# A change to a kernel

A Trainium2 kernel in raw Bass. Each change is traced through the code before it is run; then its result is given, and at the end why.

## The inputs

From the reference program:

~~~python
D_MODEL = 1024
BATCH = 1
SEQ = 512
DEPTH = 1
RWKV_HEADS = 8
RWKV_HEAD_DIM = 64
RWKV_DIM = RWKV_HEADS * RWKV_HEAD_DIM
RWKV_W_LORA = 64
RWKV_A_LORA = 64
RWKV_G_LORA = 128
RWKV_GN_EPS = 64e-5
MLA_HEADS = 8
MLA_Q_LORA = 256
MLA_KV_LORA = 128
MLA_NOPE_DIM = 64
MLA_ROPE_DIM = 32
MLA_V_DIM = 64
MLA_DIM = MLA_HEADS * MLA_V_DIM
ROPE_BASE = 10000.0
DIFF_HEADS = 4
DIFF_QK_DIM = 64
DIFF_V_DIM = 2 * DIFF_QK_DIM
DIFF_DIM = DIFF_HEADS * DIFF_V_DIM
REL_BUCKETS = 32
REL_MAX_DISTANCE = 128
D_FF = 2816
CONV_WIDTH = 3
N_BRANCHES = 3
Q_BLOCK = 128
NORM_EPS = 1e-6
RWKV_COLS = 3 * RWKV_DIM + RWKV_W_LORA + RWKV_A_LORA + RWKV_G_LORA
MLA_COLS = MLA_Q_LORA + MLA_KV_LORA + MLA_ROPE_DIM
DIFF_COLS = 2 * (DIFF_HEADS * 2 * DIFF_QK_DIM) + DIFF_DIM
GATE_COLS = N_BRANCHES * D_MODEL
IN_COLS = RWKV_COLS + MLA_COLS + DIFF_COLS + GATE_COLS
IN_SPLITS = (RWKV_COLS, RWKV_COLS + MLA_COLS, RWKV_COLS + MLA_COLS + DIFF_COLS)
DEPTH_2 = 2
HEAD_DIM = 64
NSA_HEADS = 8
def setup_inputs(seed=0):
    out = dict(first_inputs(seed))
    for name, value in second_inputs(seed + 1).items():
        if name != "x":
            out[name + "_2"] = value
    return out
def setup_inputs(seed=0):
    import zlib
    import numpy as np
    out = dict(_drawn_inputs(seed))
    spreads = {}
    factors = {'b_gate': 2.701,
     'rwkv_w2': 42.75,
     'rwkv_a0': 5.14,
     'rwkv_k_k': 21.028,
     'rwkv_k_a': 3.632,
     'rwkv_ln_w': 15.892,
     'rwkv_ln_b': 42.897,
     'mla_q_norm': 8.0,
     'mla_kv_norm': 8.0,
     'diff_subln': 12.096,
     'ffn_conv_b': 12.802,
     'cmp_pe_2': 8.0,
     'gm_ln_g_2': 4.086,
     'gm_ln_b_2': 4.77,
     'gm_bs_2': 3.224,
     'norm_ffn': 5.568}
    for name, (base, spread) in spreads.items():
        noise = np.random.default_rng([zlib.crc32(name.encode()), seed]).standard_normal(out[name].shape)
        drawn = base * np.exp(spread * noise) if base else spread * noise
        out[name] = jnp.asarray(drawn.astype(out[name].dtype))
    for name, factor in factors.items():
        out[name] = (out[name] * factor).astype(out[name].dtype)
    return out
~~~

## The kernel

This version passes the check below. Parts that the changes do not touch are left out, as marked.

~~~python
import math
from contextlib import ExitStack
from itertools import chain
import numpy as np
import concourse.bass as bass
from concourse import mybir
F32 = mybir.dt.float32
F32R = mybir.dt.float32r
BF16 = mybir.dt.bfloat16
I32 = mybir.dt.int32
ALU = mybir.AluOpType
ACT = mybir.ActivationFunctionType
AX = mybir.AxisListType.X
MUL, ADD, SUB, MAX = ALU.mult, ALU.add, ALU.subtract, ALU.max
T = 512
# ... lines 16 to 18 left out
NST = 5
NWS = 3
HID = 11
def c128(start):
    return np.arange(start, start + 128)
def const_table():
    p = np.arange(128)
    i64 = np.arange(64)
# ... lines 27 to 76 left out
class Queued:
    def activation(self, *a, **kw):
        return lambda eng: eng.activation(*a, **kw)
    def tensor_tensor(self, *a, **kw):
        return lambda eng: eng.tensor_tensor(*a, **kw)
    def tensor_scalar(self, *a, **kw):
        return lambda eng: eng.tensor_scalar(*a, **kw)
    def scalar_tensor_tensor(self, *a, **kw):
        return lambda eng: eng.scalar_tensor_tensor(*a, **kw)
    def tensor_reduce(self, *a, **kw):
        return lambda eng: eng.tensor_reduce(*a, **kw)
    def reciprocal(self, *a, **kw):
        return lambda eng: eng.reciprocal(*a, **kw)
    def memset(self, *a, **kw):
        return lambda eng: eng.memset(*a, **kw)
    def tensor_copy(self, *a, **kw):
        return lambda eng: eng.tensor_copy(*a, **kw)
    def tensor_tensor_scan(self, *a, **kw):
        return lambda eng: eng.tensor_tensor_scan(*a, **kw)
# ... lines 96 to 99 left out
QUEUED = Queued()
class Prog:
# ... lines 102 to 112 left out
    def semaphore(self, name):
        return self.ctx.enter_context(self.nc.semaphore(name))
    def wait(self, e, toks):
        for tok in toks:
            if tok is None:
                continue
            if isinstance(tok, list):
                self.wait(e, tok)
                continue
            sem, v = tok
            if self.seen[e].get(id(sem), 0) < v:
                self.seen[e][id(sem)] = v
                self.q[e].append(lambda eng, sem=sem, v=v: eng.wait_ge(sem, v))
    def emit(self, e, toks, fn, inc=True):
        self.wait(e, toks)
        fn = fn(QUEUED)
        if inc:
            self.n[e] += 1
            sem = self.sem[e]
            self.q[e].append(lambda eng: fn(eng).then_inc(sem, 1))
            return (sem, self.n[e])
        self.q[e].append(fn)
    def now(self, e):
        return (self.sem[e], self.n[e])
    def act(self, fn, *toks, alone=False):
        return self.emit("act", [None if alone else self.now("act"), *toks], fn)
    def dve(self, fn, *toks, alone=False):
        return self.emit("dve", [None if alone else self.now("dve"), *toks], fn)
    def pool(self, fn, *toks, alone=False):
        return self.emit("pool", [None if alone else self.now("pool"), *toks], fn)
    def pe(self, fn, *toks, inc=False):
        return self.emit("pe", toks, fn, inc)
    def load(self, out, src, *toks, e="sp"):
        sem = self.semaphore(f"d{len(self.loads)}")
        self.wait(e, toks)
        self.q[e].append(lambda eng: eng.dma_start(out, src).then_inc(sem, 16))
        self.loads.append((sem, 16))
        return (sem, 16)
    def barrier(self):
        toks = [self.now(x) for x in ("pe", "act", "dve", "pool")]
        for e in ("pe", "act", "dve", "pool"):
            self.wait(e, toks)
        return toks
    def bank(self):
        b = self.banks.pop(0)
        return Bank(self, b)
class Bank:
# ... lines 160 to 162 left out
    def mm(self, out, lhsT, rhs, start, stop, *toks, inc=False):
        toks = list(toks)
        if self.first:
            toks.append(self.k.bank_free[self.b])
            self.first = False
        return self.k.pe(lambda e: e.matmul(out, lhsT, rhs, start=start, stop=stop, skip_group_check=True), *toks, inc=inc)
    def tr(self, out, in_, ident, *toks, inc=False):
        toks = list(toks)
# ... lines 171 to 174 left out
    def free(self, *toks):
        self.k.bank_free[self.b] = list(toks)
        self.k.banks.append(self.b)
class Weights:
    def __init__(self, k, plan, stage, wh, wl):
        self.k, self.plan = k, plan
        self.stage, self.wh, self.wl = stage, wh, wl
        self.specs = []
        self.raw = []
# ... lines 184 to 186 left out
        self.dsem = [k.semaphore(f"w{i}") for i in range(NST)]
        self.stage_free = [[] for _ in range(NST)]
        self.split_free = [[] for _ in range(NWS)]
        self.ready = {}
# ... lines 191 to 193 left out
    def _need(self, n):
        k = self.k
        total = len(self.plan) if self.plan is not None else n + 1
        while self.split < total:
            m = self.split
            while self.loaded < total and self.stage_free[self.loaded % NST] is not None:
                j = self.loaded
                s = j % NST
                k.wait("sp", self.stage_free[s])
                self.stage_free[s] = None
                self._load(j, self.dsem[s], self.stage[s])
                self.loaded += 1
            landed = (self.dsem[m % NST], 16 * (m // NST + 1))
# ... lines 207 to 211 left out
            else:
# ... lines 213 to 218 left out
                self.ready[m] = (w, b)
            self.split += 1
        assert self.split > n
    def _load(self, n, sem, dst):
        self.k.q["sp"].append(lambda eng: eng.dma_start(dst, self.k.wdram[n]).then_inc(sem, 16))
    def block(self, spec, raw=False):
        i = len(self.specs)
        self.specs.append(spec)
        n, j = divmod(i, 8)
        if j == 0:
            self.raw.append(raw)
            self._need(n)
        assert self.raw[n] == raw
        self.cur = n
        w, tok = self.ready[n]
        cols = slice(j * 128, j * 128 + 128)
        if raw:
            return self.stage[n % NST][:, cols], tok
        return self.wh[w][:, cols], self.wl[w][:, cols], tok
    def wide(self, spec, n512=True):
        assert len(self.specs) % 4 == 0
        name, idx, rows, cols = spec
        for j in range(4):
            h, l, tok = self.block((name, idx, rows, cols[j * 128:(j + 1) * 128]))
            if j == 0:
                h0, l0 = h, l
# ... lines 245 to 250 stand in the diff
            self.stage_free[n % NST] = [tok]
        else:
            self.split_free[self.ready[n][0]] = [tok]
    def last(self):
        return len(self.specs) % 8 == 0
    def pad(self):
        while len(self.specs) % 8:
            self.specs.append(None)
class Arena:
    def __init__(self, base, at, cols):
        self.base, self.at, self.end = base, at, cols
    def t(self, cols):
        a = self.at
        self.at += cols
        assert self.at <= self.end, (self.at, self.end)
        return self.base[:, a:a + cols]
    def ts(self, n, cols):
        return [self.t(cols) for _ in range(n)]
def fe(spec_cols, name, idx, kt, mt_rows=None):
    return [(name, idx, c128(k * 128) if mt_rows is None else mt_rows[k * 128:(k + 1) * 128], spec_cols) for k in range(kt)]
class Net:
    def __init__(self, k, W, mem):
        self.k, self.W, self.m = k, W, mem
        self.kc, self.vec = mem["kc"], mem["vec"]
        self.X = [mem["X"][:, t * T:(t + 1) * T] for t in range(8)]
        self.HH = [mem["HH"][:, t * T:(t + 1) * T] for t in range(8)]
        self.HL = [mem["HL"][:, t * T:(t + 1) * T] for t in range(8)]
        self.AH = [mem["AH"][:, t * T:(t + 1) * T] for t in range(12)]
        self.AL = [mem["AL"][:, t * T:(t + 1) * T] for t in range(12)]
    def C(self, name, a=0, b=None):
        at, n = self.m["koff"][name]
        return self.kc[:, at + a:at + (n if b is None else b)]
    def V(self, name, i):
        at, n = self.m["voff"][name]
        assert i < n
        return self.vec[:, at + i:at + i + 1]
    def linear(self, specs, hi, lo, ready):
        W, k = self.W, self.k
        b = k.bank()
        for i, s in enumerate(specs):
            wh, wl, tok = W.block(s)
            end = i == len(specs) - 1
            b.mm(b.ap, wh, hi[i], i == 0, False, tok, ready[i] if isinstance(ready, list) else ready)
            b.mm(b.ap, wh, lo[i], False, False)
            last = b.mm(b.ap, wl, hi[i], False, end, inc=end or W.last())
            if W.last():
                W.used(last)
        return b, last
# ... lines 299 to 308 left out
    def _sums_mm(self, stop):
        s, k = self.ss, self.k
        sq, tok, i = s["held"]
        s["pe"][i % 2] = s["b"].mm(s["b"].ap, self.C("ones"), sq, i == 0, stop, tok, inc=True)
    def sums_add(self, x, tok):
# ... lines 314 to 316 left out
        sq = s["tmp"][i % 2]
# ... lines 318 to 333 left out
    def norm_split(self, src, gain, rs, tmp, hi, lo, tok, shift=None):
        k = self.k
        pe = k.now("pe")
        n, used, out, held = len(tmp), {}, [], None
# ... lines 338 to 359 left out
    def softmax_factor(self, st, tok, gate=None):
# ... lines 361 to 377 left out
    def turn(self, P, nk, PT, tok, pt_free, rows=128):
        k = self.k
        b = k.bank()
        for kt in range(nk):
            last = b.tr(b.ap[0:rows, kt * 128:(kt + 1) * 128], P[:, kt * 128:kt * 128 + rows], self.C("ident"), tok, inc=kt == nk - 1)
        a = k.act(lambda e: e.activation(PT[0:rows, 0:nk * 128], b.ap[0:rows, 0:nk * 128], ACT.Copy), last, pt_free, alone=True)
        b.free(a)
        return a, last
    def ffn(self, up, down, act_tile, resid, ready):
        k, W = self.k, self.W
        for half in range(2):
            done_before = k.now("pe")
            ready2 = []
            for j in range(HID):
                g = half * HID + j
                bg, tg = self.linear(fe(c128(g * 128), *up, 8), self.HH, self.HL, ready)
                bv, tv = self.linear(fe(c128(DFF + g * 128), *up, 8), self.HH, self.HL, ready)
                f, tok = act_tile(g, bg, tg, bv, tv)
                ready2.append(self.split(f, self.AH[j], self.AL[j], tok, done_before))
            if half:
                self.sums_start()
            for m in range(8):
                specs = [(down[0], down[1], c128((half * HID + j) * 128), c128(m * 128)) for j in range(HID)]
                b, t = self.linear(specs, self.AH, self.AL, ready2)
                r = resid(m, b, t)
                b.free(r)
# ... lines 404 to 618 stand in the diff
    a = k.act(lambda e: e.activation(x, src_bank.ap[:, 0:n], ACT.Copy, scale=scale), tok, k.now("dve"), k.now("pe"))
    src_bank.free(a)
    b = k.bank()
    t = b.mm(b.ap[:, 0:n], perm, x, True, True, a, inc=True)
    v = k.dve(lambda e: e.tensor_tensor(tmp, b.ap[:, 0:n], tab_s, MUL), t)
    b.free(v)
    k.dve(lambda e: e.tensor_tensor(x, x, tab_c, MUL), a, t)
    if out is None:
        return None
    return k.dve(lambda e: e.tensor_tensor(out, x, tmp, ADD), k.now("pe"), k.now("act"))
def mla(net, A, oM, ready):
    k, W, C, V = net.k, net.W, net.C, net.V
    m = net.m
    base = 1792
    cosT, sinT = A.ts(2, 512)
    ang, tmp, t2, kr, tr = m["nrm"][1:6]
    posi = tmp.bitcast(I32)
    tp = k.load(posi, k.dram["pos"].partition_broadcast(128), e="pool")
    k.dve(lambda e: e.tensor_copy(ang, posi), tp)
    k.dve(lambda e: e.tensor_scalar(ang, ang, C("invf"), None, MUL))
    PI2 = [6.28125, 0.0019350051879882812, 3.0198e-07]
    PI2[2] = 2 * math.pi - PI2[0] - PI2[1]
    kf, ki = t2, tmp.bitcast(I32)
    for out, shift in ((sinT, 0.0), (cosT, math.pi / 2)):
        k.dve(lambda e, shift=shift: e.tensor_scalar(kf, ang, 1.0 / (2 * math.pi), shift / (2 * math.pi), MUL, ADD), k.now("act"))
# ... lines 644 to 652 left out
    tcs = k.dve(lambda e: e.tensor_scalar(sinT, sinT, C("sgn1"), None, MUL), a)
    cq, ckv = A.ts(2, 512), A.t(512)
    for i, dst in enumerate(cq + [ckv]):
# ... lines 656 to 668 left out
    scale = 96 ** -0.5
# ... lines 670 to 675 left out
    for t2_ in range(2):
# ... lines 677 to 679 left out
        for r in range(4):
            rows = slice(32 * r, 32 * r + 32)
# ... lines 682 to 702 left out
    def s2(it):
        j, n = it["n"] % NB, (it["i"] + 1) * 128
        P = it["P"] = Pb[j][:, 0:n]
# ... lines 706 to 709 left out
        it["t2"] = k.dve(lambda e: e.tensor_scalar(P, P, f, None, MUL))
# ... lines 711 to 728 left out
def wide(net, specs, hi, lo, dst, tok, evac=None):
    k, W = net.k, net.W
    banks = [k.bank() for _ in range(4)]
    for i, s in enumerate(specs):
        wh, wl, tw = W.wide(s)
        end = i == len(specs) - 1
        for tb in range(4):
# ... lines 736 to 741 left out
    for tb in range(4):
# ... lines 743 to 752 left out
def rel_bias(net, A, bias):
    k = net.k
    NC = 1280
# ... lines 756 to 784 left out
def diff(net, A, oD, bias, ready):
    k, W, C, V = net.k, net.W, net.C, net.V
# ... lines 787 to 800 left out
    for i, dst in enumerate(qT + kT):
# ... lines 802 to 808 left out
    on, sq = net.m["nrm"][2:4]
    pf, ptf = [None] * NB, [None] * NB
    items = [dict(h=h, i=i, n=4 * h + i) for h in range(4) for i in range(4)]
    def s1(it):
        h, i = it["h"], it["i"]
        it["b"], it["t"] = [], []
        for mp in range(2):
            rows = slice(64 * mp, 64 * mp + 64)
# ... lines 817 to 819 left out
    def s2(it):
# ... lines 821 to 827 left out
        for mp in range(2):
            P = Pb[2 * j + mp][:, 0:n]
# ... lines 830 to 836 left out
        it["t2"] = k.dve(lambda e: e.scalar_tensor_tensor(P0, P1, f1, P0, MUL, ADD))
# ... lines 838 to 859 left out
def merge_first(net, A, oAll, ready):
    k, W, C, V = net.k, net.W, net.C, net.V
    base = 1792 + 416 + 1536
    rdy = [net.split(oAll[j], net.AH[j], net.AL[j]) for j in range(12)]
    mg = A.ts(8, 512)
    gt, tm = net.m["nrm"][3:5], net.m["nrm"][5]
    n = 0
    for m in range(8):
        for br, nm in enumerate(("w_branch_rwkv", "w_branch_mla", "w_branch_diff")):
            b, t = net.linear(fe(c128(base + br * 1024 + m * 128), "w_in", (0,), 8), net.HH, net.HL, ready)
            g = gt[n % 2]
            n += 1
            a = k.act(lambda e, b=b, g=g, i=br * 8 + m: e.activation(g, b.ap, ACT.Sigmoid, bias=V("b_gate", i)), t, k.now("dve"))
            b.free(a)
            b, t = net.linear(fe(c128(m * 128), nm, (0,), 4), net.AH[4 * br:4 * br + 4], net.AL[4 * br:4 * br + 4], rdy[4 * br:4 * br + 4])
            dst = mg[m] if br == 0 else tm
            v = k.dve(lambda e, b=b, g=g, dst=dst: e.tensor_tensor(dst, g, b.ap, MUL), t, a)
            b.free(v)
            if br:
                k.dve(lambda e, m=m: e.tensor_tensor(mg[m], mg[m], tm, ADD))
    project_back(net, mg, "w_o", (0,), lambda m, b: (lambda e: e.tensor_tensor(net.X[m], b.ap, net.X[m], ADD)))
def project_back(net, mg, name, idx, into):
    k = net.k
    pe = k.now("pe")
    rdy = [net.split(mg[m], net.HH[m], net.HL[m], k.now("dve"), pe) for m in range(8)]
    net.sums_start()
    for m in range(8):
        b, t = net.linear(fe(c128(m * 128), name, idx, 8), net.HH, net.HL, rdy)
        v = k.dve(into(m, b), t)
# ... lines 889 to 895 stand in the diff
    for x in X:
        net.sums_add(x, k.boot)
    t = net.sums_end(D, 1e-6, nrm[2])
    ready = net.norm_split(X, lambda i: V("norm_mix", i), nrm[2], nrm[3:6], net.HH, net.HL, t)
# ... lines 900 to 908 stand in the diff
        for _ in g:
            pass
    k.barrier()
    for _ in diff(net, net.m["arena"](8 * T), o[4:8], bias, ready):
        pass
    k.barrier()
# ... lines 915 to 920 stand in the diff
    t = net.sums_end(D, 1e-6, nrm[2])
    ready = net.norm_split(X, lambda i: V("norm_ffn", i), nrm[2], nrm[3:6], net.HH, net.HL, t)
    u = [A.t(514) for _ in range(4)]
    cv = [A.t(512) for _ in range(4)]
    for x in u:
        k.dve(lambda e, x=x: e.memset(x[:, 0:2], 0.0))
    def act_tile(g, bg, tg, bv, tv):
        par = 2 * (g % 2)
        vs = []
        for j, (b, t, col) in enumerate(((bg, tg, g), (bv, tv, 22 + g))):
            x, y = u[par + j], cv[par + j]
            k.act(lambda e: e.activation(x[:, 2:514], b.ap, ACT.Copy), t, k.now("dve"), alone=True)
            a = k.act(lambda e: e.activation(y, b.ap, ACT.Identity, scale=V("cw2", col), bias=V("cb", col)), alone=True)
            b.free(a)
            k.dve(lambda e: e.scalar_tensor_tensor(y, x[:, 1:513], V("cw1", col), y, MUL, ADD), a, alone=True)
            vs.append(k.dve(lambda e: e.scalar_tensor_tensor(y, x[:, 0:512], V("cw0", col), y, MUL, ADD)))
        f = cv[par]
        a2 = k.act(lambda e: e.activation(f, f, ACT.Silu), vs[0], alone=True)
        return f, k.dve(lambda e: e.tensor_tensor(f, f, cv[par + 1], MUL), a2)
    net.ffn(("ffn_w_up", (0,)), ("ffn_w_down", (0,)), act_tile,
            lambda m, b, t: k.dve(lambda e: e.tensor_tensor(X[m], b.ap, X[m], ADD), t), ready)
    final_norm(net, "norm_final")
    net.sums_start()
    for x in X:
        net.sums_add(x, k.now("dve"))
def final_norm(net, gain):
    k, V, X = net.k, net.V, net.X
    rs = net.m["nrm"][2]
# ... lines 949 to 963 stand in the diff
    b.free(v)
    for sub in range(3):
        ga, _ = net.m["voff"][f"g{l}{sub}"]
        k.dve(lambda e, sub=sub, ga=ga: e.scalar_tensor_tensor(
            mod[:, 72 + 8 * sub:80 + 8 * sub], mod[:, 24 * sub + 8:24 * sub + 16], 1.0, net.vec[:, ga:ga + 8], ADD, MUL))
        if sub != 1:
            v = k.dve(lambda e, sub=sub: e.tensor_scalar(mod[:, 24 * sub + 16:24 * sub + 24], mod[:, 24 * sub + 16:24 * sub + 24], 0.5, None, MUL))
def adanorm(net, mod, sub):
    k, X, nrm = net.k, net.X, net.m["nrm"]
    t = net.sums_end(D, 1e-6, nrm[2])
    return net.norm_split(X, lambda i: mod[:, 72 + 8 * sub + i:73 + 8 * sub + i], nrm[2], nrm[3:6], net.HH, net.HL, t,
                          shift=lambda i: mod[:, 24 * sub + i:24 * sub + i + 1])
def swiglu(net, l, sub, which):
    k, X = net.k, net.X
    mod = net.m["mod"][l]
    k.barrier()
    ready = adanorm(net, mod, sub)
    f = net.m["arena_a"]().ts(3, 512)
    def act_tile(g, bg, tg, bv, tv):
        y = f[g % 3]
        a = k.act(lambda e: e.activation(y, bg.ap, ACT.Silu), tg, k.now("dve"), alone=True)
        bg.free(a)
        v = k.dve(lambda e: e.tensor_tensor(y, y, bv.ap, MUL), a, tv, alone=True)
# ... lines 987 to 991 left out
def mixer(net, l):
    k, W, C, V, X = net.k, net.W, net.C, net.V, net.X
# ... lines 994 to 996 left out
    A = net.m["arena"]()
# ... lines 998 to 1004 left out
    ready = adanorm(net, mod, 1)
    k.wait("dve", [trope])
# ... lines 1007 to 1016 left out
    for dst, j in ((ks, 2), (kw, 4)):
        b, t = lin(c128(kv + j * 128))
        rope(net, cos2, sin2, C("perm64"), b, t, x, dst, tmp)
    for dst, j in ((kc, 0), (vc, 1)):
# ... lines 1021 to 1031 left out
    for j, src in ((0, kc), (1, vc)):
# ... lines 1033 to 1038 left out
        for g in range(2):
            rows = slice(64 * g, 64 * g + 64)
# ... lines 1041 to 1063 left out
    def s1(it):
        h, i = it["h"], it["i"]
        rows = slice(64 * (h // 4), 64 * (h // 4) + 64)
# ... lines 1067 to 1073 left out
    def s2(it):
        h, i, part = it["h"], it["i"], it["part"]
        j = it["n"] % NB
        n = 31 if part == 0 else (i + 1) * 128
        P = it["P"] = Pb[j][:, 0:max(n, 32)]
        it["te"] = net.softmax_exp(it["b"].ap[:, 0:n], P[:, 0:n], st[j], it["t"], pf[j])
        it["b"].free(it["te"])
    def s2b(it):
        h, i, part = it["h"], it["i"], it["part"]
        P = it["P"] if part else it["P"][:, 0:31]
        f = net.softmax_factor(st[it["n"] % NB], it["te"], gate=Vs[i][:, 256 + 3 * h + part:257 + 3 * h + part])
        if part == 0 and i == 0:
            it["t2"] = k.dve(lambda e: e.scalar_tensor_tensor(P, P, f, C("cmpmul", 0, 31), MUL, MUL))
        else:
            it["t2"] = k.dve(lambda e: e.tensor_scalar(P, P, f, None, MUL))
    def s3(it):
        j = it["n"] % NB
        it["PT"] = PTb[j]
        nk, rows = (1, 31) if it["part"] == 0 else (it["i"] + 1, 128)
        it["t3"], pf[j] = net.turn(it["P"], nk, it["PT"], it["t2"], ptf[j], rows=rows)
    obank = [None]
    def s4(it):
        h, i, part = it["h"], it["i"], it["part"]
# ... lines 1097 to 1113 left out
    for n, _ in enumerate(net.pipeline(items, [s1, s2, s2b, s3, s4], OFFSETS)):
        if n % 3 == 2:
            next(side, None)
    for _ in side:
# ... lines 1118 to 1125 left out
    for m in range(8):
        for br, (pn, rows) in enumerate((("proj_a_2", prow), ("proj_b_2", None))):
# ... lines 1128 to 1133 left out
            dst = mg[m] if br == 0 else tm
# ... lines 1135 to 1140 left out
def gmlp(net, l, A, lin, yT, ready, ug, vg, gw):
    k, W, C = net.k, net.W, net.C
# ... lines 1143 to 1163 left out
    st, sq = A.t(8), nrm[4]
    for tb in range(4):
# ... lines 1166 to 1172 left out
        k.dve(lambda e, tb=tb: e.scalar_tensor_tensor(vg[tb], vg[tb], st[:, 5:6], lng, MUL, MUL), tln)
        k.dve(lambda e, tb=tb: e.tensor_tensor(vg[tb], vg[tb], lnb, ADD))
# ... lines 1175 to 1178 left out
    for i in range(4):
        b = k.bank()
        for p in range(2):
            g = 2 * i + p
            for n in range(4):
                t = b.mm(b.ap[64 * p:64 * p + 64, n * 128:(n + 1) * 128], vg[n][:, 64 * g:64 * g + 64], gw[:, 128 * g:128 * g + 128],
                         True, True, v, inc=(p == 1 and n == 3))
# ... lines 1186 to 1200 left out
def build(nc, ctx, plan, drams, psum_names):
    k = Prog(nc, ctx)
    k.dram = drams
# ... lines 1204 to 1212 left out
    koff, kn = offsets(kinds)
# ... lines 1214 to 1218 left out
    mem["X"] = sb("X", 8 * T)
    mem["HH"], mem["HL"] = sb("HH", 8 * T, F32R), sb("HL", 8 * T, F32R)
    mem["nrm_all"] = sb("nrm", 6 * T)
    mem["nrm"] = [mem["nrm_all"][:, t * T:(t + 1) * T] for t in range(6)]
    stage = [sb(f"st{i}", 1024) for i in range(NST)]
# ... lines 1224 to 1231 left out
    a_at = top - 2 * 12 * T * 4
    mem["AH"] = sb("AH", 12 * T, F32R, at=a_at)
    mem["AL"] = sb("AL", 12 * T, F32R, at=a_at + 12 * T * 4)
    m_at = top - 2 * 3 * T * 4
    MH, ML = sb("MH", 3 * T, F32R, at=m_at), sb("ML", 3 * T, F32R, at=m_at + 3 * T * 4)
    mem["MH"] = [MH[:, i * T:(i + 1) * T] for i in range(3)]
    mem["ML"] = [ML[:, i * T:(i + 1) * T] for i in range(3)]
    mem["arena"] = lambda at=0: Arena(big, at, ncols)
    mem["arena_a"] = lambda at=0: Arena(big, at, ncols - 2 * 12 * T)
    mem["arena_m"] = lambda at=0: Arena(big, at, ncols - 2 * 3 * T)
    k.psum = [ctx.enter_context(nc.psum_tensor(f"ps{i}_{psum_names}", [128, T], F32))[:, :] for i in range(8)]
    W = Weights(k, plan, stage, wh, wl)
    net = Net(k, W, mem)
    boot = [k.load(mem["kc"], drams["kc"]), k.load(mem["vec"], drams["vec"])]
    for i in range(8):
        boot.append(k.load(net.X[i], drams["xT"][i]))
    for e in ("act", "dve", "pe"):
        k.wait(e, boot)
    k.act(lambda e: e.activation(mem["identb"], net.C("ident"), ACT.Copy))
    k.act(lambda e: e.activation(mem["causalb"], net.C("causal"), ACT.Copy))
    k.boot = k.act(lambda e: e.activation(mem["cmpb"], net.C("cmpadd"), ACT.Copy))
    for e in ("pe", "dve"):
        k.wait(e, [k.boot])
# ... lines 1255 to 1261 stand in the diff
    for i in range(8):
        outs.append(k.load(drams["out"][i], net.X[i], done))
    k.wait("sp", outs)
    return k, W
def const_sizes():
    return [(n, a.shape[1]) for n, a in const_table()[0].items()]
def program(nc, drams, plan, tag):
    with ExitStack() as ctx:
        k, W = build(nc, ctx, plan, drams, tag)
        if plan is None:
            return W
        assert len(plan) == len(W.raw)
        block = ctx.enter_context(nc.Block())
# ... lines 1275 to 1279 left out
        block.sync(play("sp"))
        block.scalar(play("act"))
        block.vector(play("dve"))
        block.gpsimd(play("pool"))
        block.tensor(play("pe"))
    return W
def pack_weights(specs, inputs):
    n = (len(specs) + 7) // 8
    out = np.zeros((n, 128, 8, 128), np.float32)
    for i, s in enumerate(specs):
        if s is None:
            continue
        name, idx, rows, cols = s
# ... lines 1293 to 1323 left out
def kernel(**inputs):
# ... lines 1325 to 1332 left out
    W = program(dry, declare(dry, arrays), None, "dry")
# ... lines 1334 to 1339 left out
~~~

## The check

Each version is built for the chip and then run in the instruction-level simulator with its race detector on. The run must end, and the outputs must be finite and agree with the reference within bounds. A version can fail by a data race, a semaphore race, a deadlock, NaN or inf, wrong values, a read of memory that it has not written, or a refusal by the build. The simulator fills memory that was never written with NaN and refuses most reads of bytes that still belong to an earlier tile. The race detector takes semaphore waits and drains, with what follows from them, as order. Queue order serves between TensorE's matmuls and transposes, except in the row-tile case below; on another engine it does not order a compute instruction's write after an earlier compute instruction's read, whatever the distance. It also counts as data races, when nothing orders them, two engines on one PSUM bank and 32-partition quadrant, reads included; two matmuls from different row tiles of one tiling mode into one bank and quadrant; and two Pool instructions in which different Q7 cores both read or both write the same 16 partitions, the cores being counted from each operand's start partition. A wait on an engine's compute instruction covers its earlier compute instructions. Most reads of SBUF or PSUM bytes last written under another tensor's name are refused, padding included.

## Change 1, to the kernel above

~~~diff
--- before.py
+++ after.py
@@ -245,6 +245,11 @@
         w = self.ready[self.cur][0]
         o = (len(self.specs) % 8 or 8) * 128 - 512
         return self.wh[w][:, o:o + 512], self.wl[w][:, o:o + 512], tok
+    def slab(self, name, idx, row, col):
+        assert self.last()
+        for j in range(8):
+            _, tok = self.block((name, idx, c128(row), c128(col + 128 * j)), raw=True)
+        return self.stage[self.cur % NST], tok
     def used(self, tok):
         n = self.cur
         if self.raw[n]:
@@ -404,215 +409,238 @@
                 if half:
                     self.sums_add(self.X[m], r)
             self.finish_slab()
-def rwkv(net, A, oR, ready):
+def rwkv(net, A, B, oR, ready):
     k, W, C, V = net.k, net.W, net.C, net.V
     EH = math.exp(-0.5)
-    w2a2, g2 = A.t(512), A.t(512)
+    w2a2, g2, wa, gs = A.ts(4, 512)
     tw = k.load(w2a2, k.dram["w2a2"], e="pool")
     tg = k.load(g2, k.dram["g2"], e="pool")
-    raw = A.ts(2, 513)
-    z = k.dve(lambda e: e.memset(raw[0][:, 0:1], 0.0))
-    z = k.dve(lambda e: e.memset(raw[1][:, 0:1], 0.0))
-    nraw = [0]
-    def proj(col_tile, out, *toks):
-        b, t = net.linear(fe(c128(col_tile * 128), "w_in", (0,), 8), net.HH, net.HL, ready)
-        r = raw[nraw[0] % 2]
-        nraw[0] += 1
-        a = k.act(lambda e: e.activation(r[:, 1:513], b.ap, ACT.Copy), t, k.now("dve"))
-        b.free(a)
-        k.dve(lambda e: e.tensor_tensor(out, r[:, 0:512], r[:, 1:513], SUB), a, *toks)
-        return k.dve(lambda e: e.scalar_tensor_tensor(out, out, V("mu", col_tile), r[:, 1:513], MUL, ADD))
-    wa, gs = A.t(512), A.t(512)
-    t = proj(12, wa)
-    twa = k.act(lambda e: e.activation(wa[0:64, :], wa[0:64, :], ACT.Tanh), t)
-    t = proj(13, gs)
-    tgs = k.act(lambda e: e.activation(gs, gs, ACT.Sigmoid), t)
-    rt, kt_, vt = A.t(512), A.t(512), A.t(512)
+    raw = B.ts(2, 513)
+    for r in raw:
+        k.dve(lambda e, r=r: e.memset(r[:, 0:1], 0.0))
     names = ["ld", "L", "c", "ci", "cp", "a", "kk", "kn", "sq", "bb", "At", "Bt", "Kt", "Rt", "bon", "G", "Bk", "Kk"]
-    s = {n: A.t(512) for n in names}
-    s.update(NT=s["ld"], X=s["L"], XT=s["cp"], Gm=s["a"], NTm=s["bb"], AKT=s["ci"], RBT=s["kk"], RKT=s["kn"],
-             Vk=rt, Ak=kt_, U0=s["Bt"], W1T=s["Kt"], y=s["At"])
-    S, U = A.t(64), A.t(64)
+    HT, NC = 256, 4
     def v3(a):
-        return a.rearrange("p (c t) -> p c t", c=8)
+        return a.rearrange("p (c t) -> p c t", c=NC)
     def bc(m):
-        return m.unsqueeze(1).to_broadcast([128, 8, 64])
-    def pairs(b, lhsT, rhs, *toks, rhs_fixed=None):
-        for p in range(2):
-            rows = slice(64 * p, 64 * p + 64)
-            for c in range(8):
-                cc = slice(64 * c, 64 * c + 64)
-                r = rhs_fixed[rows, :] if rhs_fixed is not None else rhs[rows, cc]
-                last = b.mm(b.ap[rows, cc], lhsT[rows, cc], r, True, True, *toks, inc=(p == 1 and c == 7))
-        return last
-    def copy_out(b, dst, tok):
-        a = k.act(lambda e: e.activation(dst, b.ap, ACT.Copy), tok, k.now("pe"), k.now("dve"))
-        b.free(a)
-        return a
-    def masked(b, dst, mask, tok):
-        v = k.dve(lambda e: e.tensor_tensor(v3(dst), v3(b.ap), bc(C(mask)), MUL), tok, k.now("pe"), k.now("act"))
-        b.free(v)
-        return v
-    for hp in range(4):
-        pe0 = k.now("pe")
-        yield
-        proj(hp, rt, pe0, k.now("act"))
-        yield
-        proj(4 + hp, kt_, pe0, k.now("act"))
-        yield
-        proj(8 + hp, vt, pe0, k.now("act"))
-        yield
-        hc = slice(hp * 128, hp * 128 + 128)
-        b = k.bank()
-        t = b.mm(b.ap, w2a2[0:64, hc], wa[0:64, :], True, True, tw, twa, inc=True)
-        a = k.act(lambda e: e.activation(s["ld"], b.ap, ACT.Sigmoid, bias=V("w0", hp)), t, k.now("dve"))
-        b.free(a)
-        b2 = k.bank()
-        t = b2.mm(b2.ap, w2a2[64:128, hc], wa[64:128, :], True, True, inc=True)
-        ta = k.act(lambda e: e.activation(s["a"], b2.ap, ACT.Sigmoid, bias=V("a0", hp)), t)
-        b2.free(ta)
-        b3 = k.bank()
-        t = b3.mm(b3.ap, g2[:, hc], gs, True, True, tg, tgs, inc=True)
-        copy_out(b3, s["G"], t)
-        yield
-        k.dve(lambda e: e.tensor_scalar(s["ld"], s["ld"], -EH, None, MUL), a)
-        k.dve(lambda e: e.tensor_tensor_scan(s["L"], C("reset"), s["ld"], 0.0, MUL, ADD))
-        t = k.dve(lambda e: e.tensor_tensor(s["cp"], s["L"], s["ld"], SUB), k.now("pe"))
-        k.act(lambda e: e.activation(s["c"], s["L"], ACT.Exp), t)
-        k.act(lambda e: e.activation(s["ci"], s["L"], ACT.Exp, scale=-1.0))
-        tc = k.act(lambda e: e.activation(s["cp"], s["cp"], ACT.Exp))
-        t = k.dve(lambda e: e.tensor_scalar(s["kk"], kt_, V("k_k", hp), None, MUL))
-        a = k.act(lambda e: e.activation(s["sq"], s["kk"], ACT.Square), t)
-        b = k.bank()
-        t = b.mm(b.ap, C("bones"), s["sq"], True, True, a, inc=True)
-        yield
-        a = k.act(lambda e: e.activation(s["sq"], b.ap, ACT.Sqrt), t)
-        b.free(a)
-        k.dve(lambda e: e.tensor_scalar(s["sq"], s["sq"], 1e-12, None, MAX), a)
-        k.dve(lambda e: e.reciprocal(s["sq"], s["sq"]))
-        k.dve(lambda e: e.tensor_tensor(s["kk"], s["kk"], s["sq"], MUL))
-        k.dve(lambda e: e.tensor_scalar(s["kn"], s["a"], 1.0, V("k_a", hp), SUB, MUL), ta)
-        k.dve(lambda e: e.scalar_tensor_tensor(s["kn"], s["kn"], 1.0, kt_, ADD, MUL))
-        k.dve(lambda e: e.tensor_tensor(s["bb"], s["kk"], s["a"], MUL))
-        k.dve(lambda e: e.tensor_tensor(s["At"], s["cp"], s["kk"], MUL), tc)
-        k.dve(lambda e: e.tensor_tensor(s["Bt"], s["bb"], s["ci"], MUL))
-        k.dve(lambda e: e.tensor_tensor(s["Kt"], s["kn"], s["ci"], MUL))
-        t = k.dve(lambda e: e.tensor_tensor(s["Rt"], s["c"], rt, MUL))
-        tb = k.dve(lambda e: e.scalar_tensor_tensor(s["sq"], rt, V("r_k", hp), s["kn"], MUL, MUL))
-        b = k.bank()
-        t1 = pairs(b, s["Bt"], s["At"], t)
-        masked(b, s["NT"], "su", t1)
-        yield
-        b = k.bank()
-        t1 = pairs(b, s["At"], s["Bt"])
-        k.dve(lambda e: e.tensor_tensor(v3(s["X"]), v3(b.ap), bc(C("l1")), MUL), t1)
-        b.free(k.now("dve"))
-        k.dve(lambda e: e.tensor_tensor(v3(s["X"]), bc(C("i64")), v3(s["X"]), SUB))
-        k.dve(lambda e: e.tensor_tensor(v3(s["XT"]), v3(s["NT"]), bc(C("u1")), MUL))
-        tx = k.dve(lambda e: e.tensor_tensor(v3(s["XT"]), bc(C("i64")), v3(s["XT"]), SUB))
-        b = k.bank()
-        t1 = pairs(b, s["Kt"], s["At"])
-        masked(b, s["AKT"], "su", t1)
-        yield
-        b = k.bank()
-        t1 = pairs(b, s["Bt"], s["Rt"])
-        masked(b, s["RBT"], "sue", t1)
-        yield
-        b = k.bank()
-        t1 = pairs(b, s["Kt"], s["Rt"])
-        masked(b, s["RKT"], "sue", t1)
-        yield
-        b = k.bank()
-        t1 = b.mm(b.ap, C("bones"), s["sq"], True, True, tb, inc=True)
-        k.dve(lambda e: e.tensor_tensor(s["bon"], b.ap, vt, MUL), t1)
-        b.free(k.now("dve"))
-        b = k.bank()
-        t1 = pairs(b, vt, None, rhs_fixed=C("i64"))
-        copy_out(b, s["Vk"], t1)
-        yield
-        b = k.bank()
-        t1 = pairs(b, s["At"], None, rhs_fixed=C("i64"))
-        copy_out(b, s["Ak"], t1)
-        yield
-        pe1 = k.now("pe")
-        cC = v3(s["c"])[:, :, 63:64].to_broadcast([128, 8, 64])
-        k.dve(lambda e: e.tensor_tensor(v3(s["Bt"]), v3(s["Bt"]), cC, MUL), pe1)
-        t = k.dve(lambda e: e.tensor_tensor(v3(s["Kt"]), v3(s["Kt"]), cC, MUL))
-        b = k.bank()
-        t1 = pairs(b, s["Bt"], None, t, rhs_fixed=C("i64"))
-        copy_out(b, s["Bk"], t1)
-        yield
-        b = k.bank()
-        t1 = pairs(b, s["Kt"], None, rhs_fixed=C("i64"))
-        copy_out(b, s["Kk"], t1)
-        yield
-        for m in (2, 4, 8, 16, 32):
-            t = k.dve(lambda e, m=m: e.tensor_tensor(v3(s["NTm"]), v3(s["NT"]), bc(C(f"u{m}")), MUL), k.now("pe"))
-            b = k.bank()
-            t1 = pairs(b, s["NTm"], s["X"], t, tx)
-            a = copy_out(b, s["Gm"], t1)
-            yield
-            b1 = k.bank()
-            t1 = pairs(b1, s["Gm"], s["XT"], a)
-            if m < 32:
-                b2 = k.bank()
-                t2 = pairs(b2, s["XT"], s["Gm"])
-                k.dve(lambda e, b2=b2: e.tensor_tensor(s["X"], s["X"], b2.ap, SUB), t2)
-                b2.free(k.now("dve"))
-            tx = k.dve(lambda e, b1=b1: e.tensor_tensor(s["XT"], s["XT"], b1.ap, SUB), t1, k.now("pe"))
-            b1.free(tx)
-            yield
-        b = k.bank()
-        t1 = pairs(b, s["AKT"], s["Vk"], k.now("act"), k.now("dve"))
-        a = copy_out(b, s["U0"], t1)
-        yield
-        b = k.bank()
-        t1 = pairs(b, s["XT"], s["U0"], a, tx)
-        a = copy_out(b, s["U0"], t1)
-        yield
-        b = k.bank()
-        t1 = pairs(b, s["Ak"], s["XT"])
-        a = copy_out(b, s["W1T"], t1)
-        yield
-        tS = k.dve(lambda e: e.memset(S, 0.0), k.now("pe"))
-        bY = k.bank()
-        for c in range(8):
-            cc = slice(64 * c, 64 * c + 64)
-            b = k.bank()
+        return m.unsqueeze(1).to_broadcast([128, NC, 64])
+    def stream(raw):
+        last = {}
+        def own(*es):
+            return [last.get(e) for e in es]
+        def act(fn, *toks):
+            last["act"] = k.act(fn, own("act"), *toks, alone=True)
+            return last["act"]
+        def dve(fn, *toks):
+            last["dve"] = k.dve(fn, own("dve"), *toks, alone=True)
+            return last["dve"]
+        def proj(col_tile, out, *toks):
+            b, t = net.linear(fe(c128(col_tile * 128), "w_in", (0,), 8), net.HH, net.HL, ready)
+            a = act(lambda e: e.activation(raw[:, 1:513], b.ap, ACT.Copy), t, own("dve"), k.boot)
+            b.free(a)
+            dve(lambda e: e.tensor_tensor(out, raw[:, 0:512], raw[:, 1:513], SUB), a, *toks)
+            return dve(lambda e: e.scalar_tensor_tensor(out, out, V("mu", col_tile), raw[:, 1:513], MUL, ADD))
+        def mm(b, out, lhsT, rhs, *toks):
+            last["pe"] = b.mm(out, lhsT, rhs, True, True, *toks, inc=True)
+            return last["pe"]
+        def pairs(b, lhsT, rhs, *toks, rhs_fixed=None):
             for p in range(2):
                 rows = slice(64 * p, 64 * p + 64)
-                t1 = b.mm(b.ap[rows, 0:64], s["W1T"][rows, cc], S[rows, :], True, True, a, tS, inc=p == 1)
-            tU = k.dve(lambda e, b=b, cc=cc: e.scalar_tensor_tensor(U, b.ap[:, 0:64], -1.0, s["U0"][:, cc], MUL, SUB), t1, a)
-            b.free(tU)
-            yield
+                for c in range(NC):
+                    cc = slice(64 * c, 64 * c + 64)
+                    r = rhs_fixed[rows, :] if rhs_fixed is not None else rhs[rows, cc]
+                    last["pe"] = b.mm(b.ap[rows, cc], lhsT[rows, cc], r, True, True, *toks, inc=(p == 1 and c == NC - 1)) or last.get("pe")
+            return last["pe"]
+        def copy_out(b, dst, tok):
+            a = act(lambda e: e.activation(dst, b.ap[:, 0:HT], ACT.Copy), tok, own("pe", "dve"))
+            b.free(a)
+            return a
+        def masked(b, dst, mask, tok):
+            v = dve(lambda e: e.tensor_tensor(v3(dst), v3(b.ap[:, 0:HT]), bc(C(mask)), MUL), tok, own("pe", "act"))
+            b.free(v)
+            return v
+        def run(hps, rkv, tiles, S, U):
+            rt5, kt5, vt5 = rkv
+            for hp in hps:
+                for i, dst in enumerate(rkv):
+                    proj(4 * i + hp, dst, own("pe", "act"))
+                    yield
+                tS = dve(lambda e: e.memset(S, 0.0), own("pe"))
+                for half in range(2):
+                    yield from part(hp, slice(HT * half, HT * half + HT), rkv, tiles, S, U, tS)
+                    tS = last["dve"]
+        def part(hp, hs, rkv, tiles, S, U, tS):
+            rt, kt_, vt = (x[:, hs] for x in rkv)
+            s = dict(zip(names, tiles))
+            s.update(NT=s["ld"], X=s["L"], XT=s["cp"], Gm=s["a"], NTm=s["bb"], AKT=s["ci"], RBT=s["kk"], RKT=s["kn"],
+                     Vk=rt, Ak=kt_, U0=s["Bt"], W1T=s["Kt"], y=s["At"])
+            hc = slice(hp * 128, hp * 128 + 128)
+            b = k.bank()
+            t = mm(b, b.ap[:, 0:HT], w2a2[0:64, hc], wa[0:64, hs], tw, twa)
+            a = act(lambda e: e.activation(s["ld"], b.ap[:, 0:HT], ACT.Sigmoid, bias=V("w0", hp)), t, own("dve"))
+            b.free(a)
             b2 = k.bank()
-            for p in range(2):
-                rows = slice(64 * p, 64 * p + 64)
-                bY.mm(bY.ap[rows, cc], S[rows, :], s["Rt"][rows, cc], True, False)
-                bY.mm(bY.ap[rows, cc], s["Vk"][rows, cc], s["RKT"][rows, cc], False, False)
-                b2.mm(b2.ap[rows, 0:64], s["Kk"][rows, cc], s["Vk"][rows, cc], True, False)
-                b2.mm(b2.ap[rows, 0:64], s["Bk"][rows, cc], U[rows, :], False, True, tU)
-                tY = bY.mm(bY.ap[rows, cc], U[rows, :], s["RBT"][rows, cc], False, True, inc=p == 1)
-            cE = s["c"][:, 64 * c + 63:64 * c + 64]
-            tS = k.dve(lambda e, b2=b2, cE=cE: e.scalar_tensor_tensor(S, S, cE, b2.ap[:, 0:64], MUL, ADD), tY)
-            b2.free(tS)
-            yield
-        a = copy_out(bY, s["y"], tY)
-        b = k.bank()
-        t1 = b.mm(b.ap, C("bones"), s["y"], True, True, a, inc=True)
-        v = k.dve(lambda e: e.scalar_tensor_tensor(s["y"], b.ap, -1.0 / 64, s["y"], MUL, ADD), t1)
-        b.free(v)
-        a = k.act(lambda e: e.activation(s["sq"], s["y"], ACT.Square), v)
-        b = k.bank()
-        t1 = b.mm(b.ap, C("bones"), s["sq"], True, True, a, inc=True)
-        v = k.dve(lambda e: e.tensor_scalar(s["sq"], b.ap, 1.0 / 64, 64e-5, MUL, ADD), t1)
-        b.free(v)
-        a = k.act(lambda e: e.activation(s["sq"], s["sq"], ACT.Sqrt), v)
-        k.dve(lambda e: e.reciprocal(s["sq"], s["sq"]), a)
-        k.dve(lambda e: e.tensor_tensor(s["y"], s["y"], s["sq"], MUL))
-        k.dve(lambda e: e.tensor_scalar(s["y"], s["y"], V("ln_w", hp), V("ln_b", hp), MUL, ADD))
-        k.dve(lambda e: e.tensor_tensor(s["y"], s["y"], s["bon"], ADD))
-        k.dve(lambda e, o=oR[hp]: e.tensor_tensor(o, s["y"], s["G"], MUL))
+            t = mm(b2, b2.ap[:, 0:HT], w2a2[64:128, hc], wa[64:128, hs])
+            ta = act(lambda e: e.activation(s["a"], b2.ap[:, 0:HT], ACT.Sigmoid, bias=V("a0", hp)), t)
+            b2.free(ta)
+            b3 = k.bank()
+            t = mm(b3, b3.ap[:, 0:HT], g2[:, hc], gs[:, hs], tg, tgs)
+            copy_out(b3, s["G"], t)
+            yield
+            dve(lambda e: e.tensor_scalar(s["ld"], s["ld"], -EH, None, MUL), a)
+            dve(lambda e: e.tensor_tensor_scan(s["L"], C("reset", 0, HT), s["ld"], 0.0, MUL, ADD))
+            t = dve(lambda e: e.tensor_tensor(s["cp"], s["L"], s["ld"], SUB), own("pe"))
+            act(lambda e: e.activation(s["c"], s["L"], ACT.Exp), t)
+            act(lambda e: e.activation(s["ci"], s["L"], ACT.Exp, scale=-1.0))
+            tc = act(lambda e: e.activation(s["cp"], s["cp"], ACT.Exp))
+            t = dve(lambda e: e.tensor_scalar(s["kk"], kt_, V("k_k", hp), None, MUL))
+            a = act(lambda e: e.activation(s["sq"], s["kk"], ACT.Square), t)
+            b = k.bank()
+            t = mm(b, b.ap[:, 0:HT], C("bones"), s["sq"], a)
+            yield
+            a = act(lambda e: e.activation(s["sq"], b.ap[:, 0:HT], ACT.Sqrt), t)
+            b.free(a)
+            dve(lambda e: e.tensor_scalar(s["sq"], s["sq"], 1e-12, None, MAX), a)
+            dve(lambda e: e.reciprocal(s["sq"], s["sq"]))
+            dve(lambda e: e.tensor_tensor(s["kk"], s["kk"], s["sq"], MUL))
+            dve(lambda e: e.tensor_scalar(s["kn"], s["a"], 1.0, V("k_a", hp), SUB, MUL), ta)
+            dve(lambda e: e.scalar_tensor_tensor(s["kn"], s["kn"], 1.0, kt_, ADD, MUL))
+            dve(lambda e: e.tensor_tensor(s["bb"], s["kk"], s["a"], MUL))
+            dve(lambda e: e.tensor_tensor(s["At"], s["cp"], s["kk"], MUL), tc)
+            dve(lambda e: e.tensor_tensor(s["Bt"], s["bb"], s["ci"], MUL))
+            dve(lambda e: e.tensor_tensor(s["Kt"], s["kn"], s["ci"], MUL))
+            t = dve(lambda e: e.tensor_tensor(s["Rt"], s["c"], rt, MUL))
+            tb = dve(lambda e: e.scalar_tensor_tensor(s["sq"], rt, V("r_k", hp), s["kn"], MUL, MUL))
+            b = k.bank()
+            t1 = pairs(b, s["Bt"], s["At"], t)
+            masked(b, s["NT"], "su", t1)
+            yield
+            b = k.bank()
+            t1 = pairs(b, s["At"], s["Bt"])
+            v = dve(lambda e: e.tensor_tensor(v3(s["X"]), v3(b.ap[:, 0:HT]), bc(C("l1")), MUL), t1)
+            b.free(v)
+            dve(lambda e: e.tensor_tensor(v3(s["X"]), bc(C("i64")), v3(s["X"]), SUB))
+            dve(lambda e: e.tensor_tensor(v3(s["XT"]), v3(s["NT"]), bc(C("u1")), MUL))
+            tx = dve(lambda e: e.tensor_tensor(v3(s["XT"]), bc(C("i64")), v3(s["XT"]), SUB))
+            b = k.bank()
+            t1 = pairs(b, s["Kt"], s["At"])
+            masked(b, s["AKT"], "su", t1)
+            yield
+            b = k.bank()
+            t1 = pairs(b, s["Bt"], s["Rt"])
+            masked(b, s["RBT"], "sue", t1)
+            yield
+            b = k.bank()
+            t1 = pairs(b, s["Kt"], s["Rt"])
+            masked(b, s["RKT"], "sue", t1)
+            yield
+            b = k.bank()
+            t1 = mm(b, b.ap[:, 0:HT], C("bones"), s["sq"], tb)
+            v = dve(lambda e: e.tensor_tensor(s["bon"], b.ap[:, 0:HT], vt, MUL), t1)
+            b.free(v)
+            b = k.bank()
+            t1 = pairs(b, vt, None, rhs_fixed=C("i64"))
+            copy_out(b, s["Vk"], t1)
+            yield
+            b = k.bank()
+            t1 = pairs(b, s["At"], None, rhs_fixed=C("i64"))
+            copy_out(b, s["Ak"], t1)
+            yield
+            cC = v3(s["c"])[:, :, 63:64].to_broadcast([128, NC, 64])
+            dve(lambda e: e.tensor_tensor(v3(s["Bt"]), v3(s["Bt"]), cC, MUL), own("pe"))
+            t = dve(lambda e: e.tensor_tensor(v3(s["Kt"]), v3(s["Kt"]), cC, MUL))
+            b = k.bank()
+            t1 = pairs(b, s["Bt"], None, t, rhs_fixed=C("i64"))
+            copy_out(b, s["Bk"], t1)
+            yield
+            b = k.bank()
+            t1 = pairs(b, s["Kt"], None, rhs_fixed=C("i64"))
+            copy_out(b, s["Kk"], t1)
+            yield
+            for m in (2, 4, 8, 16, 32):
+                t = dve(lambda e, m=m: e.tensor_tensor(v3(s["NTm"]), v3(s["NT"]), bc(C(f"u{m}")), MUL), own("pe"))
+                b = k.bank()
+                t1 = pairs(b, s["NTm"], s["X"], t, tx)
+                a = copy_out(b, s["Gm"], t1)
+                yield
+                b1 = k.bank()
+                t1 = pairs(b1, s["Gm"], s["XT"], a)
+                if m < 32:
+                    b2 = k.bank()
+                    t2 = pairs(b2, s["XT"], s["Gm"])
+                    v = dve(lambda e, b2=b2: e.tensor_tensor(s["X"], s["X"], b2.ap[:, 0:HT], SUB), t2)
+                    b2.free(v)
+                tx = dve(lambda e, b1=b1: e.tensor_tensor(s["XT"], s["XT"], b1.ap[:, 0:HT], SUB), t1, own("pe"))
+                b1.free(tx)
+                yield
+            b = k.bank()
+            t1 = pairs(b, s["AKT"], s["Vk"], own("act", "dve"))
+            a = copy_out(b, s["U0"], t1)
+            yield
+            b = k.bank()
+            t1 = pairs(b, s["XT"], s["U0"], a, tx)
+            a = copy_out(b, s["U0"], t1)
+            yield
+            b = k.bank()
+            t1 = pairs(b, s["Ak"], s["XT"])
+            a = copy_out(b, s["W1T"], t1)
+            yield
+            bY = k.bank()
+            for c in range(NC):
+                cc = slice(64 * c, 64 * c + 64)
+                b = k.bank()
+                for p in range(2):
+                    rows = slice(64 * p, 64 * p + 64)
+                    t1 = b.mm(b.ap[rows, 0:64], s["W1T"][rows, cc], S[rows, :], True, True, a, tS, inc=p == 1)
+                tU = dve(lambda e, b=b, cc=cc: e.scalar_tensor_tensor(U, b.ap[:, 0:64], -1.0, s["U0"][:, cc], MUL, SUB), t1, a)
+                b.free(tU)
+                yield
+                b2 = k.bank()
+                for p in range(2):
+                    rows = slice(64 * p, 64 * p + 64)
+                    bY.mm(bY.ap[rows, cc], S[rows, :], s["Rt"][rows, cc], True, False)
+                    bY.mm(bY.ap[rows, cc], s["Vk"][rows, cc], s["RKT"][rows, cc], False, False)
+                    b2.mm(b2.ap[rows, 0:64], s["Kk"][rows, cc], s["Vk"][rows, cc], True, False)
+                    b2.mm(b2.ap[rows, 0:64], s["Bk"][rows, cc], U[rows, :], False, True, tU)
+                    tY = bY.mm(bY.ap[rows, cc], U[rows, :], s["RBT"][rows, cc], False, True, inc=p == 1)
+                last["pe"] = tY
+                cE = s["c"][:, 64 * c + 63:64 * c + 64]
+                tS = dve(lambda e, b2=b2, cE=cE: e.scalar_tensor_tensor(S, S, cE, b2.ap[:, 0:64], MUL, ADD), tY)
+                b2.free(tS)
+                yield
+            a = copy_out(bY, s["y"], tY)
+            b = k.bank()
+            t1 = mm(b, b.ap[:, 0:HT], C("bones"), s["y"], a)
+            v = dve(lambda e: e.scalar_tensor_tensor(s["y"], b.ap[:, 0:HT], -1.0 / 64, s["y"], MUL, ADD), t1)
+            b.free(v)
+            yield
+            a = act(lambda e: e.activation(s["sq"], s["y"], ACT.Square), v)
+            b = k.bank()
+            t1 = mm(b, b.ap[:, 0:HT], C("bones"), s["sq"], a)
+            v = dve(lambda e: e.tensor_scalar(s["sq"], b.ap[:, 0:HT], 1.0 / 64, 64e-5, MUL, ADD), t1)
+            b.free(v)
+            yield
+            a = act(lambda e: e.activation(s["sq"], s["sq"], ACT.Sqrt), v)
+            dve(lambda e: e.reciprocal(s["sq"], s["sq"]), a)
+            dve(lambda e: e.tensor_tensor(s["y"], s["y"], s["sq"], MUL))
+            dve(lambda e: e.tensor_scalar(s["y"], s["y"], V("ln_w", hp), V("ln_b", hp), MUL, ADD))
+            dve(lambda e: e.tensor_tensor(s["y"], s["y"], s["bon"], ADD))
+            dve(lambda e: e.tensor_tensor(oR[hp][:, hs], s["y"], s["G"], MUL))
+            yield
+        return act, proj, run
+    act, proj, run = stream(raw[0])
+    t = proj(12, wa, k.now("dve"))
+    twa = act(lambda e: e.activation(wa[0:64, :], wa[0:64, :], ACT.Tanh), t)
+    t = proj(13, gs)
+    tgs = act(lambda e: e.activation(gs, gs, ACT.Sigmoid), t)
+    k.wait("act", [k.now("dve")])
+    runs = [r((2 * i, 2 * i + 1), A.ts(3, 512), A.ts(18, HT), A.t(64), A.t(64))
+            for i, r in enumerate((run, stream(raw[1])[2]))]
+    while runs:
+        for r in list(runs):
+            if next(r, runs) is runs:
+                runs.remove(r)
+        yield
     net.finish_slab()
 def rope(net, tab_c, tab_s, perm, src_bank, tok, x, out, tmp, rows=slice(0, 128), n=512, scale=1.0):
     k = net.k
@@ -889,7 +917,7 @@
         b.free(v)
         net.sums_add(net.X[m], v)
     net.finish_slab()
-def first_block(net, fill):
+def first_block(net):
     k, V, C, X = net.k, net.V, net.C, net.X
     nrm = net.m["nrm"]
     net.sums_start()
@@ -900,9 +928,12 @@
     k.barrier()
     o = net.m["arena"]().ts(12, 512)
     bias = net.m["arena"](net.m["ncols"] - 4 * 1280).ts(4, 1280)
+    B = Arena(net.m["X"], 0, 8 * T)
+    acc = B.ts(2, 1024)
+    fill = chain(*(modulation(net, l, net.m["cs"], acc) for l in range(2)))
     A = net.m["arena"](4 * T)
     gb = rel_bias(net, A, bias)
-    for _ in rwkv(net, A, o[0:4], ready):
+    for _ in rwkv(net, A, B, o[0:4], ready):
         next(gb, None)
         next(fill, None)
     for g in (gb, fill):
@@ -915,6 +946,8 @@
     for _ in mla(net, net.m["arena_m"](12 * T), o[8:12], ready):
         pass
     k.barrier()
+    for i in range(8):
+        k.wait("dve", [k.load(X[i], k.dram["xT"][i], k.now("pe"), k.now("pool"))])
     merge_first(net, net.m["arena_a"](12 * T), o[0:4] + o[8:12] + o[4:8], ready)
     k.barrier()
     A = net.m["arena_a"]()
@@ -949,15 +982,25 @@
     t = net.sums_end(D, 1e-6, rs)
     for i in range(8):
         k.dve(lambda e, i=i: e.scalar_tensor_tensor(X[i], X[i], V(gain, i), rs, MUL, MUL), t, k.now("act"))
-def modulation(net, l, cs):
+def modulation(net, l, cs, acc):
     k, W, V = net.k, net.W, net.V
     b = k.bank()
-    for j in range(72):
+    free = [None, None]
+    for jg in range(9):
+        ac = acc[jg % 2]
         for i in range(8):
-            w, tok = W.block(("ada_w_2", (l,), c128(i * 128), c128(j * 128)), raw=True)
-            t = b.mm(b.ap[:, j:j + 1], w, cs[:, i:i + 1], i == 0, i == 7, tok, net.m["tcs"], inc=i == 7)
-        W.used(t)
-        yield
+            w, tok = W.slab("ada_w_2", (l,), i * 128, jg * 1024)
+            c = cs[:, i:i + 1]
+            if i == 0:
+                v = k.pool(lambda e, w=w, c=c, ac=ac: e.tensor_scalar(ac, w, c, None, MUL), tok, net.m["tcs"], free[jg % 2])
+            else:
+                k.pool(lambda e, w=w, c=c: e.tensor_scalar(w, w, c, None, MUL), tok)
+                v = k.pool(lambda e, w=w, ac=ac: e.tensor_tensor(ac, ac, w, ADD))
+            W.used(v)
+            yield
+        for j in range(8):
+            t = b.mm(b.ap[:, 8 * jg + j:8 * jg + j + 1], ac[:, 128 * j:128 * j + 128], net.C("ones", 0, 1), True, True, v, inc=j == 7)
+        free[jg % 2] = t
     mod = net.m["mod"][l]
     at, _ = net.m["voff"][f"ada_b{l}"]
     v = k.dve(lambda e: e.tensor_tensor(mod[:, 0:72], b.ap[:, 0:72], net.vec[:, at:at + 72], ADD), t)
@@ -1255,7 +1298,7 @@
     cs = mem["cs"]
     at, _ = voff["c"]
     mem["tcs"] = k.act(lambda e: e.activation(cs, net.vec[:, at:at + 8], ACT.Silu))
-    first_block(net, chain(modulation(net, 0, cs), modulation(net, 1, cs)))
+    first_block(net)
     second_block(net)
     done = k.now("dve")
     outs = []
~~~

### Trace

1. Hunks in order.
   - `Weights.slab` takes eight raw blocks and hands back a whole stage slot [128,1024] with its landing token.
   - `rwkv` gains an arena `B` that holds `raw`, halves its tiles to HT=256, and runs two streams with private `last` tokens instead of `k.now`.
   - `first_block` lays `B` over `net.m["X"]`, takes `acc` (two [128,1024] tiles), and chains two `modulation` generators that share `acc`. `rwkv` gets `B`.
   - Before `merge_first`, X is reloaded from `xT` by eight DMAs.
   - `modulation` multiplies and accumulates on Pool, then sums over partitions on PE with `ones`.
   - `build` calls `first_block(net)`.

2. Slab shapes. `slab` asserts `self.last()`. Each `proj` issues one `linear` of 8 blocks, so the spec count stays a multiple of 8 between steps. Eight raw blocks fill slab n, and block j sits in columns 128j to 128j+127, as `pack_weights` packs by `(n, 128, 8, 128)`. The stage tile has 1024 columns, so the returned tile fits.

3. Arithmetic of `modulation`. The accumulator is ac[p,col] = sum over i of w_i[p,col]*cs[p,i]. The matmul with `lhsT = ac[:,128j:128j+128]` and a [128,1] `ones` sums over p into PSUM column 8*jg+j, where jg=0..8 gives columns 0..71. That equals the old result if `ones` holds 1.0. The table is left out, but `_sums_mm` uses the same matrix with `sums_end(D, ...)` receiving the divisor. Pool touches only SBUF (`w`, `c`, `ac`), which GpSimd may do.

4. Is the stage slot released too early? Pool rewrites `w` in place, adds it into `ac`, and `W.used(v)` records that last Pool token. The next load into the slot does `k.wait("sp", self.stage_free[s])`, so the DMA follows the final Pool read.

5. X as scratch. `norm_split` reads X, then `k.barrier()` makes all four compute engines wait for one another before `B` is used. That orders ACT's writes of `raw[:, 1:513]`, DVE's memsets and Pool's writes of `acc` after the earlier reads. The memset of column 0 in `raw[1]` reaches stream 2's first DVE read through the earlier DVE wait of `proj(12, wa, k.now("dve"))`, which covers both memsets.

6. X reload. The loads wait only on `k.now("pe")` and `k.now("pool")`. Does that cover ACT's and DVE's use of `raw`? The barrier after the fill is drained makes PE wait for ACT and DVE before `diff`. PE's later counted instructions in `diff` and `mla` therefore follow them, and their latest count is what the load waits for. `k.wait("dve", ...)` then precedes `merge_first`, whose final addition reads X on DVE. This access is ordered.

7. Streams. Stream 1 and stream 2 have separate `raw`, 18 tiles, `S` and `U`. `own("pe")` names that stream's last counted matmul. In the chunk loop, `last["pe"] = tY` is recorded before `tS`, which waits for `tY`, so `last["dve"]` at the start of the second half already follows all PE reads of `U`, `Vk`, `RKT` and `Kk`. The ACT write of `s["ld"]` waits for `own("dve")`. The next `hp` passes `own("pe", "act")` to `proj` before overwriting `rt`. No loss shows within a stream.

8. Banks. A stream holds `bY` over its chunk yields, or one `b` over the normalising yield. `modulation` holds one bank throughout. Two streams plus one modulation plus temporaries stay under eight. Arena growth in `rwkv` is from 13,954 columns to 14,592 (1024+1024+2*(1536+4608+128)), 638 columns. `ncols` and the share used by `rel_bias` are left out, so that total cannot be formed.

9. `acc` inside one modulation. At jg=0, `free[0]` is None and acc[0] is written. Eight matmuls read it, and `free[0] = t`. At jg=2 the first Pool write waits for `free[0]`. A middle trip, jg=5, uses acc[1] and waits for jg=3's `t`. At jg=8 acc[0] waits for jg=6's `t`, and jg=8's matmuls then read acc[0], leaving a new `t`. Within one generator the reuse is guarded.

10. What happens where the chain passes from l=0 to l=1? `fill = chain(*(modulation(net, l, net.m["cs"], acc) for l in range(2)))` gives both the same `acc`, while each starts with `free = [None, None]`. After the yield for jg=8, i=7, one `next(fill)` emits the eight matmuls reading acc[0], the DVE tail that waits for `t`, and returns. The chain at once enters l=1, jg=0, with `ac = acc[0]`, and emits `k.pool(... tensor_scalar(ac, w, c, None, MUL), tok, net.m["tcs"], free[jg % 2])` with `free[0]` None.

11. Could another wait on that Pool instruction cover the PE reads?
    - `k.now("pool")` covers Pool only, up to the `v` for which the matmuls also wait.
    - `tok` is the landing of a weight slab. Its load waits for a stage freed by tokens recorded earlier.
    - `tcs` is an old ACT token.
    - If `_need` emits splits on Pool here (those lines are left out), their `split_free` tokens come from `W.used` calls made before `t`, thus from lower PE counts. No PE instruction is emitted between `t` and this Pool write.
    - The DVE tail waits for `t`, but nothing makes Pool wait for DVE.

    PE's read and Pool's overwrite of acc[0] both hang only on `v`. The Trainium skill's architecture page says the engines run in parallel and that a cross-engine dependency needs a semaphore. This write after read has none.

12. Is the crossing really reached? Each modulation yields 72 times. Any steps left after `rwkv` are drained by the `for g in (gb, fill)` loop, so the crossing is emitted either way. At l=1, jg=1, acc[1] likewise lacks the wait for jg=7's reads, though waits in between may cover it.

13. Weighing. The unordered pair on acc[0] is present on every schedule: PE reads columns 0:1024 of that tile for l=0, jg=8, while Pool overwrites them for l=1, jg=0. Wrong values in the last eight modulation columns of layer 0 could follow, but the detector would meet the missing order first. A space refusal is possible only through sizes that are not printed. The forecast is a data race.

Verdict before the run: it fails with a data race (chance of passing: 5 in 100).

### Result

The version failed with a data race.

~~~text
RaceCondition: Single-core race (core 0)
READ(X_57) without proper synchronization with prior op WRITE(X_57) which is Pool instruction #146, but this READ is only synchronized with Pool instructions through #145.
Prior Instruction I-13465 :  PL TensorScalarPtr wait:S[w4]>=272 out=[dt.float32@X_57_set:[[4096, 128], [1, 1024]]] in=[dt.float32@st4_65_set:[[1024, 128], [1, 1024]], dt.float32@cs_53_set:[[8, 128], [1, 1]]] op0=AluOpType.mult reverse0=False op1=AluOpType.bypass reverse1=False apply_transpose=False is_tensor_scalar_addr=False is_scalar_tensor_tensor=False is_tensor_tensor_scan=False negate_second_output=False  update:S[s_pool]++1
Current Instruction I-15499 :  PE Matmult wait:S[s_pool]>=135 out=[dt.float32@ps5_run_set+64:[[512, 128], [1, 1]]] in=[dt.float32@kc_49_set+128:[[2274, 128], [1, 1]], dt.float32@X_57_set:[[4096, 128], [1, 128]]] start_tensor_calc=True stop_tensor_calc=True tile_size=(128, 128) tile_position=(0, 0) 
~~~

## Trying a fix

Step 10 found it. The read is layer 0's `jg=8`, `j=0` matmul: `ps5` column 64, `s_pool>=135`, which is 9*15 Pool instructions. The write from `st4` after `w4>=272` is slab 84, layer 1's first `tensor_scalar`. A repair must carry the last PE tokens in `free` across generators.

~~~diff
--- before.py
+++ after.py
@@ -931,5 +931,6 @@
     B = Arena(net.m["X"], 0, 8 * T)
     acc = B.ts(2, 1024)
-    fill = chain(*(modulation(net, l, net.m["cs"], acc) for l in range(2)))
+    acc_free = [None, None]
+    fill = chain(*(modulation(net, l, net.m["cs"], acc, acc_free) for l in range(2)))
     A = net.m["arena"](4 * T)
     gb = rel_bias(net, A, bias)
@@ -983,8 +984,7 @@
     for i in range(8):
         k.dve(lambda e, i=i: e.scalar_tensor_tensor(X[i], X[i], V(gain, i), rs, MUL, MUL), t, k.now("act"))
-def modulation(net, l, cs, acc):
+def modulation(net, l, cs, acc, free):
     k, W, V = net.k, net.W, net.V
     b = k.bank()
-    free = [None, None]
     for jg in range(9):
         ac = acc[jg % 2]
~~~

Layer 1 finds `free[0]` and `free[1]` holding the tokens of layer 0's `jg=8` and `jg=7`, so Pool overwrites each accumulator only after PE has read it. The matmuls wait only for earlier Pool work, so no cycle arises, and no space is added. The rest of layer 1, the reload of X and the final numbers lie after the stopped point and may hide another fault; left-out arena sizes add some doubt. A pass is more likely than not. Chance of passing: 83 in 100.

The patched version passed the check.

The pass confirms the cause: with one `acc_free` list the missing order is gone, and no second fault showed. The patched version was not run on a chip. It cures the fault and gives up only the unsafe overlap at the crossing. The forecast says "The matmuls wait only for earlier Pool work", but layer 1's first matmul also waits for `self.k.bank_free[self.b]`, whose tokens are of earlier instructions, so still no cycle arises. Nor must a repair carry the tokens in `free`: any wait that puts Pool's first write to each accumulator after those PE reads would do. No other printed place needs mending.

## Why change 1 failed

A write after another engine's read of the same bytes must be ordered after that read, by a semaphore wait or by a chain of waits through other engines. The check takes semaphore waits and drains as order, and the Trainium skill's architecture page says that engines run in parallel and synchronize only through semaphores. Before the change PE read the weight slot itself, and `W.used(t)` kept the next load behind that read; no scratch tile was shared. A chip would be exposed to the same overwrite, which could give wrong modulation columns (not run).

The trace in hindsight. Steps 10 and 11 decided it and hold: the restarted `free` list and the search for another covering wait. In the simulator the overwrite came first, so the message is worded as a read after a write.

Step 7 is too wide where it says that `own("pe")` names the stream's last counted matmul: the counted last matmul of `net.linear` in `proj` and `t1` in the chunk loop are not stored in `last`. Its conclusion stands, since those of `net.linear` read no tile of the stream and each `t1` is followed on PE by the recorded `tY`. The recounts agree: 13,954 and 14,592 columns, 638 more; 72 yields per generator.

Step 8's bank count leaves out `rel_bias`, whose body is not printed, so it rested partly on a guess. Step 3 on `ones` and step 11 on `_need` also touched left-out lines. The patched version, with the same buffers and banks, settles space, bank count and the `ones` sum for the simulator.

Step 12's second doubt, `acc[1]` at l=1 `jg=1`, was not reported; the shared list carries that wait too.

To carry over. When a change lets successive generators share scratch buffers, check that the tokens guarding reuse are shared as well, or that another wait covers the reuse, by tracing, for each buffer, the first write of the second generator against the last cross-engine read of the first.
